# Transformer block with two attentions, product-key experts, state-space and gated convolution

A Trainium2 kernel in Tile, and a series of changes to it. Each change is traced through the code, then its result is given.

The kernel runs 512 tokens as four tiles of 128 through attention mixers, an expert layer with gathered rows (`peer`), and a state-space and convolution block (`block_c`). TensorE does products and transposes into eight PSUM banks. These carry the tags `mm` and `sb` with two slots each, and `p0`, `p1`, `a0` and `a1` with one each. VectorE and ScalarE empty the banks, apply norms, softmax and gates, and split some operands into high and low parts. Tiles come from tagged pools, and a tag's slot is given out again once its earlier tile has been read. Semaphores and slot waits are generated from these tile accesses.

## The inputs

The reference program's inputs, by name, type and shape:

~~~text
x: float32 [1, 512, 1024]
norm1_g: float32 [1, 1024]
w_in: float32 [1, 1024, 4352]
na_rpb: float32 [1, 8, 15, 31]
gqa_q_norm_g: float32 [1, 64]
gqa_k_norm_g: float32 [1, 64]
w_proj_a: float32 [1, 512, 1024]
w_proj_b: float32 [1, 512, 1024]
w_out: float32 [1, 1024, 1024]
norm2_g: float32 [1, 1024]
peer_w_q: float32 [1, 1024, 2048]
peer_sub_keys: float32 [1, 8, 2, 128, 128]
peer_u: float32 [1, 16384, 1024]
peer_v: float32 [1, 16384, 1024]
norm_f_g: float32 [1024]
p_2: float32 [1, 1, 512, 256]
norm_pre_2: float32 [1, 1024]
norm_post_2: float32 [1, 1024]
w_in_2: float32 [1, 1024, 6416]
ssd_conv_w_2: float32 [1, 4, 1280]
ssd_conv_b_2: float32 [1, 1280]
dt_bias_2: float32 [1, 16]
a_log_2: float32 [1, 16]
d_skip_2: float32 [1, 16]
ssd_norm_2: float32 [1, 1024]
sc_conv_w_2: float32 [1, 3, 1024]
w_out_2: float32 [1, 2048, 1024]
w_ple_gate_2: float32 [1, 1024, 1024]
w_ple_proj_2: float32 [1, 256, 1024]
~~~

## The kernel

This version passes the check below. Parts that the changes do not touch are left out, as marked.

~~~python
from contextlib import ExitStack
from itertools import chain
import numpy as np
import concourse.bass as bass
from concourse import mybir
from concourse.masks import make_identity
F32 = mybir.dt.float32
F32R = mybir.dt.float32r
BF16 = mybir.dt.bfloat16
I32 = mybir.dt.int32
U32 = mybir.dt.uint32
AF = mybir.ActivationFunctionType
OP = mybir.AluOpType
AX = mybir.AxisListType
P = 128
S = 512
D = 1024
NT = 4
EPS = 1e-6
BIG = -3.0e38
def _blocks(w, nb):
    return np.ascontiguousarray(w.reshape(8, P, nb, P).transpose(2, 1, 0, 3))
def _moving(w, n):
    k, c = w.shape
    kk = 1024 // n
    w = w.reshape(k // (kk * P), kk, P, c // n, n).transpose(3, 0, 2, 1, 4)
    return np.ascontiguousarray(w)
def _col(v):
    return np.ascontiguousarray(v.reshape(-1, P).T)
def _swap():
    return np.concatenate([np.arange(16, 32), np.arange(0, 16), np.arange(48, 64), np.arange(32, 48)])
def _tables():
# ... lines 33 to 39 left out
    rope = np.stack([np.tile(cos.T, (2, 1)), np.tile(sin.T, (2, 1))], 1)
# ... lines 41 to 52 left out
def _na_bias(rpb):
    c = np.arange(64)
    cs = np.clip(c - 8, 0, 48)
    inw = (c[None, :] >= cs[:, None]) & (c[None, :] < cs[:, None] + 16)
    dc = np.clip(c[None, :] - c[:, None], -15, 15) + 15
    out = np.full((2, 64, 8, 14, 64), BIG, dtype=rpb.dtype)
    for r2 in range(2):
        for dl in range(14):
            dr = dl + 1 - r2
            g = rpb[:, dr, :][:, dc]
            out[r2, :, :, dl, :] = np.where(inw[:, None, :], g.transpose(1, 0, 2), np.asarray(BIG, rpb.dtype))
    return np.ascontiguousarray(out.reshape(P, 8, 14 * 64))
def layout(inp):
# ... lines 66 to 93 left out
    a["gqk"] = np.ascontiguousarray(np.tile(np.stack([gq, gq[sw], gk, gk[sw]], 1), (2, 1)))
# ... lines 95 to 97 left out
    a["wdt"] = np.ascontiguousarray(w2[:, 1280:1296].reshape(8, P, 16).transpose(1, 0, 2))
    a["cw"] = np.ascontiguousarray(g("ssd_conv_w_2").reshape(4, 10, P).transpose(2, 1, 0))
    a["cb"] = _col(g("ssd_conv_b_2"))
    a["scw"] = np.ascontiguousarray(g("sc_conv_w_2").reshape(3, 8, P).transpose(2, 1, 0))
    a["heads"] = np.ascontiguousarray(np.stack([g("dt_bias_2"), g("a_log_2")]))
    a["dsk"] = _col(np.repeat(g("d_skip_2"), 64))
    a["ssn"] = _col(g("ssd_norm_2"))
    a["wo2"] = _moving(g("w_out_2"), 512)
    a["wpg"] = _moving(g("w_ple_gate_2"), 512)
# ... lines 107 to 111 left out
def program(tc, a, out):
    nc = tc.nc
    V, A, T, G, SP = nc.vector, nc.scalar, nc.tensor, nc.gpsimd, nc.sync
    first, rest = [0], [1, 2, 3]
    NG = 256
    with ExitStack() as ctx:
        cst = ctx.enter_context(tc.tile_pool(name="cst", bufs=1))
        wp = ctx.enter_context(tc.tile_pool(name="wp", bufs=4))
        gathering = ctx.enter_context(ExitStack())
        keep = ctx.enter_context(tc.tile_pool(name="keep", bufs=1))
        sm = ctx.enter_context(tc.tile_pool(name="sm", bufs=6))
        ps = ctx.enter_context(tc.tile_pool(name="ps", bufs=1, space=bass.MemoryType.PSUM))
        def const(name, shape, src, pool=None):
            t = (pool or cst).tile(shape, F32, tag=name, name=name)
            SP.dma_start(t, src)
            return t
        turns, turn = {"y": ["p0"]}, {}
        def bank(name, tag="mm"):
            if tag in turns:
                turn[tag] = turn.get(tag, -1) + 1
                tag = turns[tag][turn[tag] % len(turns[tag])]
            return ps.tile([P, 512], F32, tag=tag, name=name, bufs=2 if tag in ("mm", "sb") else 1)
        def wtile(src, n):
            t = wp.tile([P, 1024 // n, n], F32, tag="w", name="w")
            SP.dma_start(t, src)
            return t
        def col(name, n=1, tag=None):
            return sm.tile([P, n], F32, tag=tag or f"c{n}", name=name)
        eps = cst.tile([P, 1], F32, tag="eps", name="eps")
        V.memset(eps, EPS)
        ones = cst.tile([P, P], F32, tag="ones", name="ones")
        V.memset(ones, 1.0)
        idn = cst.tile([P, P], F32, tag="idn", name="idn")
        make_identity(nc, idn)
        two = cst.tile([P, 3, 64], F32, tag="two", name="two")
# ... lines 147 to 149 left out
        xres = keep.tile([P, NT, D], F32, tag="xres", name="xres")
        xn, pre = {}, {}
        HALVES = [slice(0, 512), slice(512, 1024)]
        def root(ss, name, tag="hf"):
            r = sm.tile([P, 1], F32, tag=tag + "1", name="r" + name)
            V.tensor_tensor(r, ss[:, 0:1], ss[:, 1:2], op=OP.add)
            A.activation(r, r, AF.Sqrt, bias=eps, scale=1.0 / D)
            V.reciprocal(r, r)
            return r
        def transpose4(dst, src):
            b = bank("tr")
            for i in range(4):
                T.transpose(b[:, i * P:(i + 1) * P], src[:, i * P:(i + 1) * P], idn)
            A.copy(dst, b.rearrange("p (a t) -> p a t", a=4))
        hk_idx, hk_gate, hk_f = {}, {}, {}
        def peer(t, gp, grp, summed=(0, 1)):
            xnp = lp.tile([P, D], F32, tag="xnp", name="xnp")
            V.scalar_tensor_tensor(xnp, xres[:, t, :], xn[t], row[0], op0=OP.mult, op1=OP.mult)
            acc = {(i, k): ps.tile([P, 512], F32, tag=f"{'ap'[k]}{i}", name="acc") for k in summed for i in range(2)}
            own = None
            for e0 in range(0, P, grp):
                gs = []
                act = sm.tile([P, grp], F32, tag="act", name="act", bufs=4)
                for e in range(e0, e0 + grp):
                    g = gp.tile([P, 2, D], F32, tag="g", name="g")
# ... lines 175 to 180 left out
                hid = sm.tile([P, grp], F32, tag="hid", name="hid", bufs=4)
                V.tensor_tensor(hid, act, hk_gate[t][:, e0:e0 + grp], op=OP.mult)
                dg = lp.tile([P, grp, 64], F32, tag="dg", name="dg", bufs=3)
# ... lines 184 to 195 left out
                if len(summed) == 1:
                    k = 1 - summed[0]
                    for j, g in enumerate(gs):
                        if own is None:
                            own = gp.tile([P, 512], F32, tag="own", name="own", bufs=1)
                            V.tensor_scalar(own, g[:, 1, HALVES[k]], hid[:, 0:1], None, op0=OP.mult)
                        else:
                            V.scalar_tensor_tensor(own, g[:, 1, HALVES[k]], hid[:, j:j + 1], own, op0=OP.mult, op1=OP.add)
            if t == NT - 1:
                A.activation(col("rt"), act[:, 0:1], AF.Sqrt, bias=eps, scale=0.0)
            parts = gp.tile([P, 2, D], F32, tag="g", name="parts")
            out = {1 - summed[0]: own}
            for k in summed:
                for i in range(2):
                    (A.copy if i else V.tensor_copy)(parts[:, i, HALVES[k]], acc[i, k])
                out[k] = bank("fold", "sb")
                for i in range(2):
                    T.matmul(out[k], folds[i].rearrange("p a b -> p (a b)"), parts[:, i, HALVES[k]], start=(i == 0), stop=(i == 1))
            acc = [out[0], out[1]]
            xt = xres[:, t, :]
            wx = lp.tile([P, D], F32, tag="xnp", name="wx")
            ss = sm.tile([P, 2, 2], F32, tag="pc2", name="ssf")
# ... lines 218 to 226 left out
            pre[t] = keep.tile([P, 1], F32, tag="pre", name="pre", bufs=2)
            V.tensor_tensor(pre[t], ss[:, 0, 1:2], ss[:, 1, 1:2], op=OP.add)
            V.tensor_scalar(pre[t], pre[t], r, r, op0=OP.mult, op1=OP.mult)
            A.activation(pre[t], pre[t], AF.Sqrt, bias=eps, scale=1.0 / D)
            V.reciprocal(pre[t], pre[t])
        row = []
        def pool(name, bufs=1, side=None):
            return tc.tile_pool(name=name, bufs=bufs, side=side, reuse_waits="tile")
        def halves(pw, w, bufs=2):
            if isinstance(pw, list):
                pw.append(pw.pop(0))
                pw, bufs = pw[-1]
            ww = pw.tile([P, 2] + list(w.shape[1:]), F32R, tag="ww", name="ww", bufs=bufs)
            A.copy(ww[:, 0], w)
            V.tensor_tensor(ww[:, 1], w, ww[:, 0], op=OP.subtract)
            return ww
        PARTS = ((0, 0), (0, 1), (1, 0))
        def rows(src, rhs, b, n, pw=None):
            w = wtile(src, P)
            if pw is None:
                for k in range(8):
                    ins = T.matmul(b[:, :n], w[:, k, :], rhs[:, k, :n], start=(k == 0), stop=(k == 7))
                return ins
            w = halves(pw, w)
            for k in range(8):
                for x, y in PARTS:
                    T.matmul(b[:, :n], w[:, x, k, :], rhs[:, y, k, :n], start=(k + x + y == 0), stop=(k == 7 and x == 1))
# ... lines 254 to 267 left out
        with pool("pa") as pa:
# ... lines 269 to 271 left out
            bd = pa.tile([P, 2, P], F32, tag="bd", name="bd")
            rope = pa.tile([P, 2, S], F32, tag="rope", name="rope")
            rstd = pa.tile([P, S], F32, tag="rstd", name="rstd")
            kv = pa.tile([P, 8, S], F32, tag="kv", name="kv")
            kTa, va = kv[:, 0:4, :], kv[:, 4:8, :]
            kTb = pa.tile([P, 2, S], F32, tag="kTb", name="kTb")
            vb = pa.tile([P, 4, P], F32, tag="vb", name="vb")
            def roped(pw, b, n, t0, gi, dst):
                raw = pw.tile([P, n], F32, tag="raw", name="raw", bufs=1)
                A.copy(raw, b[:, :n])
                sq = pw.tile([P, n], F32, tag="rsq", name="rsq", bufs=1)
# ... lines 283 to 289 left out
                rot = pw.tile([P, n], F32, tag="rot", name="rot", bufs=1)
# ... lines 291 to 294 left out
            with pool("ph") as ph:
                h0 = ph.tile([P, 8, P], F32, tag="h0", name="h0")
                hl = ph.tile([P, 2, 8, P], F32R, tag="hl", name="hl")
                with pool("p0", 2) as pw:
                    hh = pw.tile([P, 2, 8, S], F32R, tag="hh", name="hh", bufs=1)
                    hT = pw.tile([P, 8, S], F32, tag="hT", name="hT", bufs=1)
# ... lines 301 to 308 left out
                    rc = pa.tile([P, NT + 1], F32, tag="rc", name="rc")
# ... lines 310 to 315 left out
                    def keys(w, b):
                        if w is not heads[0]:
                            w = halves(pw, w)
                        for k in range(8):
                            for x, y in PARTS:
                                T.matmul(b, w[:, x, k, :], hh[:, y, k, :], start=(k + x + y == 0), stop=(k == 7 and x == 1))
# ... lines 322 to 332 left out
                    for t in range(NT):
                        dg = pw.tile([P, P], F32, tag="dg", name="dg")
# ... lines 335 to 365 left out
                def mix_rest(tiles, hs):
                    n = len(tiles) * P
                    with pool("p2") as py:
                        yT = py.tile([P, 8, n], F32, tag="yT", name="yT")
                        mT = py.tile([P, 8, n], F32, tag="mT", name="mT")
                        gb = []
                        def gate(i, w, dst):
                            b = bank("ga")
                            rows(w[i], hs, b, n)
                            A.activation(dst[:, i, :], b[:, :n], AF.Tanh, scale=0.5)
                        def spread(u):
                            if u < 8:
                                gate(u, a["wga"], mT)
                            if 12 <= u < 20:
                                if not gb:
                                    gb.append(pa.tile([P, 8, n], F32, tag="kv", name="gb"))
                                gate(u - 12, a["wgb"], gb[0])
                        def put(i, b):
                            A.copy(yT[:, i, :n], b[:, :n])
                        with pool("p2a", 2) as pw:
                            mixers(pw, tiles, hs, put, spread)
                        merge(tiles, yT, mT, gb[0])
                def mix_first(hs, hl):
                    used = [0]
                    def abank():
                        used[0] += 1
                        return ps.tile([P, 512], F32, tag=("p1", "a0", "a1")[used[0] % 3], name="mf")
                    with pool("p2") as py:
                        yT = py.tile([P, 2, 8, P], F32R, tag="yT", name="yT")
                        sg = py.tile([P, 2, D], F32, tag="sg", name="sg")
                        wws = [(py, 3)]
                        held = []
                        def put(i, b):
                            A.copy(yT[:, 0, i, :], b[:, :P])
                            V.tensor_tensor(yT[:, 1, i, :], b[:, :P], yT[:, 0, i, :], op=OP.subtract)
                        def product(b, lhs, k0, src, start, stop):
                            w = halves(wws, wtile(src, 512))
                            for j in range(2):
                                for x, y in PARTS:
                                    T.matmul(b, lhs[:, x, k0 + j, :], w[:, y, j, :], start=start and j + x + y == 0,
                                             stop=stop and j == 1 and x == 1)
                        def gates(u):
                            kind, half, part = u // 4, u // 2 % 2, u % 2
                            if part == 0:
                                held.append(abank())
                            for i in (2 * part, 2 * part + 1):
                                product(held[-1], hl, 2 * i, a["wgm"][kind, half, i], i == 0, i == 3)
                            if part == 1:
                                A.activation(sg[:, kind, HALVES[half]], held[-1], AF.Tanh, scale=rc[:, NT:])
                        with pool("p2a", 2) as pw:
                            mixers(pw, first, hs, put, gates)
                        for kind in range(2):
                            for half in range(2):
                                b = abank() if kind == 0 else bank("pj", "sb")
                                for i in range(2):
                                    product(b, yT, 4 * kind + 2 * i, a["wpm"][kind, half, i], i == 0, i == 1)
                                o = sg[:, kind, HALVES[half]]
                                V.scalar_tensor_tensor(o, o, 1.0, b, op0=OP.add, op1=OP.mult)
                        mT = py.tile([P, 2, 8, P], F32R, tag="mT", name="mT")
                        for half in range(2):
                            o = sg[:, 0, HALVES[half]]
                            V.tensor_tensor(o, o, sg[:, 1, HALVES[half]], op=OP.add)
                            b = bank("tr")
                            for j in range(4):
                                T.transpose(b[:, j * P:(j + 1) * P], o[:, j * P:(j + 1) * P], idn)
                            b3 = b.rearrange("p (a t) -> p a t", a=4)
                            hi, lo = (mT[:, x, 4 * half:4 * half + 4, :] for x in range(2))
                            A.copy(hi, b3)
                            V.tensor_tensor(lo, b3, hi, op=OP.subtract)
                        bs = [abank() for _ in range(2)]
                        for i in range(4):
                            for half in range(2):
                                product(bs[half], mT, 2 * i, a["wout"][half, i], i == 0, i == 3)
                        for half in range(2):
                            xs = xres[:, 0, HALVES[half]]
                            V.scalar_tensor_tensor(xs, bs[half], 0.5, xs, op0=OP.mult, op1=OP.add)
                def mixers(pw, tiles, hs, put, beside):
# ... lines 443 to 449 left out
                    def project(kind, c):
                        b = bank("q")
                        own = kind and nt == 1
                        q = pw.tile([P, n], F32, tag=f"q{c}" if own else "q", name="qT", bufs=1 if own else 2)
# ... lines 454 to 456 left out
                        else:
                            A.activation(q[:, :n], b[:, :n], AF.Copy, scale=0.125)
                            for s in range(2):
                                tab = pw.tile([P, hi - lo], F32, tag="nab", name="nab", bufs=2)
                                SP.dma_start(tab, a["nab"][:, 2 * c + s, lo:hi])
                                tabs[c, s] = tab
                        qs[kind, c] = q
                    def scores(kind, c, i):
                        t, q = tiles[i], qs[kind, c]
                        bb = []
                        for s in range(2):
                            r = slice(64 * s, 64 * s + 64)
                            b = bank("s", "sb")
                            keys = kTb[r, c // 2, :] if kind else kTa[r, c, :]
                            T.matmul(b, q[r, i * P:(i + 1) * P], keys, start=True, stop=True)
                            bb.append(b)
                        for s in range(2):
                            b = bb[s]
                            p = pw.tile([P, S], F32, tag="s", name="s", bufs=5)
                            mx, nm = col("mx"), col("nm")
                            if kind:
                                V.tensor_reduce(mx, b, axis=AX.X, op=OP.max, negate=True)
                                A.activation(p, b, AF.Exp, bias=mx, accum_out=nm)
                            else:
                                V.tensor_tensor_reduce(p, b, tabs[c, s][:, (6 - 2 * t) * 64 - lo:(14 - 2 * t) * 64 - lo],
                                                       -1.0, -BIG, op0=OP.add, op1=OP.min, accum_out=mx)
                                A.activation(p, p, AF.Exp, bias=mx, scale=-1.0, accum_out=nm)
                            V.reciprocal(nm, nm)
                            if nt == 1:
                                V.tensor_scalar(p, p, nm, None, op0=OP.mult)
                            else:
                                A.activation(p, p, AF.Copy, scale=nm)
                            soft[kind, c, i, s] = p
                    def weigh(kind, c, i):
                        if i == 0:
                            outs[kind, c] = bank("y", "y")
                        pTs = []
                        for s in range(2):
                            prob = soft[kind, c, i, s]
                            b = bank("pT")
                            for k in range(4):
                                T.transpose(b[:, k * P:(k + 1) * P], prob[:, k * P:(k + 1) * P], idn)
                            pT = pw.tile([P, 4, P], F32, tag="pT", name="pT", bufs=2)
                            A.copy(pT, b.rearrange("p (a t) -> p a t", a=4))
                            pTs.append(pT)
                        for k in range(4):
                            for s in range(2):
                                h = 2 * c + s
                                vals = vb[:, k, (c // 2) * 64:(c // 2 + 1) * 64] if kind else va[:, k, h * 64:(h + 1) * 64]
                                T.matmul(outs[kind, c][64 * s:64 * s + 64, i * P:(i + 1) * P], vals, pTs[s][:, k, :],
                                         start=(k == 0), stop=(k == 3), skip_group_check=True)
                        if i == nt - 1:
                            put(4 * kind + c, outs[kind, c])
                    ahead = 2
                    for u in range(len(units) + ahead):
# ... lines 512 to 521 left out
                def merge(tiles, yT, mT, gb):
                    n = len(tiles) * P
                    for d in range(8):
                        w = wtile(a["wproj"][d], P)
                        sg = mT[:, d, :], gb[:, d, :]
                        for j, o in enumerate(sg):
                            b = bank("pj", "sb")
                            for k in range(4):
                                T.matmul(b[:, :n], w[:, 4 * j + k, :], yT[:, 4 * j + k, :n], start=(k == 0), stop=(k == 3))
                            V.scalar_tensor_tensor(o, o, 1.0, b[:, :n], op0=OP.add, op1=OP.mult)
                        V.tensor_tensor(sg[0], sg[0], sg[1], op=OP.add)
                    for half in range(2):
                        bs = [bank("xo") for _ in tiles]
                        cols(bs, mT, [(i, a["wout"][half, i]) for i in range(4)])
                        for i, t in enumerate(tiles):
                            xs = xres[:, t, half * 512:(half + 1) * 512]
                            V.scalar_tensor_tensor(xs, bs[i], 0.5, xs, op0=OP.mult, op1=OP.add)
                mix_first(h0, hl)
            lp = gathering.enter_context(tc.tile_pool(name="late", bufs=1, side="right", reuse_waits="tile"))
            row += [const(f"row{i}", [P, D], a["rows"][i][None].to_broadcast([P, D]), lp) for i in range(2)]
            iota = lp.tile([P, 16], BF16, tag="iotab", name="iotab")
            V.tensor_copy(iota, const("iota", [P, 16], a["iota"], lp))
            def queries(pw, tiles, steps, after, hook=None):
                n = len(tiles) * P
                subk = pw.tile([P, 16, P], F32, tag="subk", name="subk")
                SP.dma_start(subk, a["subk"])
                xT = pw.tile([P, 8, n], F32, tag="xT", name="xT")
                for i, t in enumerate(tiles):
                    scr = sm.tile([P, D], F32, tag="scr", name="scr", bufs=1)
                    for hf, h in enumerate(HALVES):
                        V.tensor_tensor(scr[:, h], xres[:, t, h], row[0][:, h], op=OP.mult)
                        transpose4(xT[:, 4 * hf:4 * hf + 4, i * P:(i + 1) * P], scr[:, h])
                    xn[t] = keep.tile([P, 1], F32, tag="xn", name="xn", bufs=4)
                    A.activation(scr, xres[:, t, :], AF.Square, accum_out=xn[t])
                    A.activation(xn[t], xn[t], AF.Sqrt, bias=eps, scale=1.0 / D)
                    V.reciprocal(xn[t], xn[t])
                for h0, nh, which in steps:
                    m, t0 = len(which) * P, (which[0] - tiles[0]) * P
                    q = pw.tile([P, 4, n], F32, tag="q", name="q", bufs=2)
                    for j in range(2 * nh):
                        b = bank("pq")
                        rows(a["wq"][2 * h0 + j], xT[:, :, t0:t0 + m], b, m)
                        A.copy(q[:, j, :m], b[:, :m])
                    for i, t in enumerate(which):
                        b = bank("sc", "sb")
                        for j in range(2 * nh):
                            T.matmul(b[:, j * P:(j + 1) * P], q[:, j, i * P:(i + 1) * P], subk[:, 2 * h0 + j, :],
                                     start=True, stop=True)
                        after(t, h0, nh, b[:, :2 * nh * P].rearrange("p (a n) -> p a n", n=P))
            def top8(vals, idx, src):
                V.max(vals[:, 0:8], src)
                V.max_index(idx[:, 0:8], vals[:, 0:8], src)
                V.match_replace(src, vals[:, 0:8], src, BIG)
                V.max(vals[:, 8:16], src)
                V.max_index(idx[:, 8:16], vals[:, 8:16], src)
            def top(pw, t, sc, h0, nh):
                nk, k0 = nh * 16, h0 * 16
                v16 = pw.tile([P, 2, 2, 16], F32, tag="v16", name="v16", bufs=1)[:, :nh]
                i16 = pw.tile([P, 2, 2, 16], U32, tag="i16", name="i16", bufs=1)[:, :nh]
                f16 = pw.tile([P, 2, 2, 16], BF16, tag="f16", name="f16", bufs=1)[:, :nh]
# ... lines 582 to 584 left out
                cand = pw.tile([P, 2, 80], F32, tag="cd", name="cand", bufs=1)[:, :nh]
# ... lines 586 to 591 left out
                bs = pw.tile([P, 2, 16], F32, tag="bs", name="bs", bufs=1)[:, :nh]
                pos = pw.tile([P, 2, 16], U32, tag="pos", name="pos", bufs=1)[:, :nh]
# ... lines 594 to 596 left out
                ru = pw.tile([P, 32], U32, tag="ru", name="ru", bufs=1)[:, :nk]
                fs = [pw.tile([P, 32], BF16, tag=f"rf{i}", name="rf", bufs=1)[:, :nk] for i in range(5)]
# ... lines 599 to 608 left out
                for s, rf in enumerate((ra, rb)):
                    oh = pw.tile([P, 2, 16, 16], BF16, tag="oh", name="oh", bufs=1)[:, :nh]
                    o2 = oh.rearrange("p h r a -> p (h r) a")
                    V.tensor_tensor(o2, rf[:, :, None].to_broadcast([P, nk, 16]),
                                    iota[:, None, :].to_broadcast([P, nk, 16]), op=OP.is_equal)
                    V.tensor_tensor(oh, oh, f16[:, :, s, None, :].to_broadcast([P, nh, 16, 16]), op=OP.mult)
                    pk = pw.tile([P, 32], F32, tag=f"pk{s}", name="pk", bufs=1)[:, :nk]
                    V.tensor_reduce(pk, o2, axis=AX.X, op=OP.add)
                    pick.append(pk)
                if h0 == 0:
                    hk_idx[t] = []
                    hk_f[t] = keep.tile([P, P], F32, tag="idxf", name="idxf", bufs=3)
                    hk_gate[t] = keep.tile([P, P], F32, tag="gate", name="gate", bufs=3)
                idx = hk_f[t][:, k0:k0 + nk]
                V.scalar_tensor_tensor(idx, pick[0], 128.0, pick[1], op0=OP.mult, op1=OP.add)
                ii = keep.tile([P, nk], I32, tag=f"idx{nk}", name="idx", bufs=11 if nk == 32 else 2)
                V.tensor_copy(ii, idx)
                hk_idx[t] += [ii[:, j:j + 1] for j in range(nk)]
                g3 = hk_gate[t][:, k0:k0 + nk].rearrange("p (h r) -> p h r", h=nh)
                V.tensor_tensor(g3, bs, bs[:, :, 0:1].to_broadcast([P, nh, 16]), op=OP.subtract)
                A.activation(bs, g3, AF.Exp)
# ... lines 630 to 633 left out
            def ranked(pt, t, h0, nh, b):
                sc = pt.tile([P, 4, P], F32, tag="sc", name="sc", bufs=2)
                A.activation(sc[:, :2 * nh, :], b, AF.Copy, scale=xn[t])
                top(pt, t, sc, h0, nh)
            with pool("ph") as ph:
                n = S - P
                h2 = ph.tile([P, 8, n], F32, tag="h2", name="h2")
# ... lines 641 to 643 left out
                with pool("pr") as pr, pool("p3") as pw:
                    steps = [(h0, nh, first) for h0, nh in ((0, 1), (1, 1), (2, 2), (4, 2), (6, 2))]
                    queries(pw, first, steps, lambda *x: ranked(pr, *x))
                turns["y"] = ["p0", "p1"]
                with pool("gp0", 6, side="right") as gp:
                    peer(0, gp, 2, (0,))
                    mix_rest(rest, h2)
        with pool("p4") as pw:
            late = rest[1:]
            sc2 = {t: pw.tile([P, 16, P], F32, tag=f"sc{t}", name=f"sc{t}") for t in late}
            def after(t, h0, nh, b):
                if t in late:
                    A.activation(sc2[t][:, 2 * h0:2 * (h0 + nh), :], b, AF.Copy, scale=xn[t])
                    return
                ranked(pw, t, h0, nh, b)
            with pool("p5") as pq:
                queries(pq, rest, [(0, 2, [1])] + [(h, 2, rest) for h in (2, 4, 6)] + [(0, 2, late)], after)
            gp = gathering.enter_context(pool("gp", 6, side="right"))
            peer(1, gp, 2)
            for t in late:
                for part in range(4):
                    top(pw, t, sc2[t][:, 4 * part:4 * part + 4, :], 2 * part, 2)
                peer(t, gp, 2)
        with tc.tile_pool(name="pc", bufs=1) as pc, tc.tile_pool(name="pd", bufs=2) as pd:
            row += [const(f"row{i}", [P, D], a["rows"][i][None].to_broadcast([P, D]), pc) for i in (2, 3)]
            tri = const("tri", [P, P], a["tri"], pc)
            seg = const("seg", [P, P], a["seg"], pc)
            wdt = const("wdt", [P, 8, 16], a["wdt"], pc)
            cw = const("cw", [P, 10, 4], a["cw"], pc)
            cbias = const("cb", [P, 10], a["cb"], pc)
            scw = const("scw", [P, 8, 3], a["scw"], pc)
            hd = const("hd", [P, 2, 16], a["heads"][None].to_broadcast([P, 2, 16]), pc)
            dsk = const("dsk", [P, 8], a["dsk"], pc)
            ssn = const("ssn", [P, 8], a["ssn"], pc)
            A.activation(hd[:, 1, :], hd[:, 1, :], AF.Exp)
            for half in (cw, cbias, ssn):
                V.tensor_scalar(half, half, 0.5, None, op0=OP.mult)
            st = pc.tile([P, 8, 64], F32, tag="st", name="st")
            halo = pc.tile([P, 10, 3], F32, tag="halo", name="halo")
            halo2 = pc.tile([P, 8, 2], F32, tag="halo2", name="halo2")
            V.memset(halo, 0.0)
            V.memset(halo2, 0.0)
            wd = pc.tile([P, 2, 8, 16], F32R, tag="wd", name="wd")
            A.copy(wd[:, 0], wdt)
            V.tensor_tensor(wd[:, 1], wdt, wd[:, 0], op=OP.subtract)
            def parted(dst, src):
                for hf in range(2):
                    b = bank("tr")
                    for j in range(4):
                        T.transpose(b[:, j * P:(j + 1) * P], src[:, hf * 512 + j * P:hf * 512 + (j + 1) * P], idn)
                    b3 = b.rearrange("p (a t) -> p a t", a=4)
                    hi, lo = (dst[:, x, 4 * hf:4 * hf + 4, :] for x in range(2))
                    A.copy(hi, b3)
                    V.tensor_tensor(lo, b3, hi, op=OP.subtract)
            def block_c(tiles, px=None):
                n = len(tiles) * P
                last = tiles[-1] == NT - 1
                tags = ["p1", "a0", "a1"] if last else ["sb"]
                if last:
                    turns["mm"] = ["mm", "mm", "p0"]
                used = [0]
                def sbank(name):
                    used[0] += 1
                    return bank(name, tags[used[0] % len(tags)])
                wws = [(pc, 2), (pc, 2)] + ([(px, 1)] if px else [])
                yc = px and px.tile([P, 2, 16, NG], F32R, tag="yc", name="yc")
                pp = px and px.tile([P, len(tiles), D], F32, tag="pp", name="pp")
                def embedded(half):
                    wpj = wtile(a["wpp"][half, 0], 512)
                    for i, t in enumerate(tiles):
                        pT = pd.tile([P, 2, P], F32, tag="raw", name="pT")
                        SP.dma_start(pT, a["pT"][:, :, t * P:(t + 1) * P])
                        b = bank("pp", "sb")
                        for k in range(2):
                            T.matmul(b, pT[:, k, :], wpj[:, k, :], start=(k == 0), stop=(k == 1))
                        yield b
# ... lines 720 to 723 left out
                hT2 = pc.tile([P, 2, 8, NG], F32R, tag="hT2", name="hT2")
                for i, t in enumerate(tiles):
                    scr = sm.tile([P, D], F32, tag="scr", name="scr", bufs=1)
# ... lines 727 to 729 left out
                xsT = pc.tile([P, 10, NG], F32, tag="xsT", name="xsT")
                for c in range(10):
                    b = bank("xbc")
                    rows(a["w2"][c], hT2, b, n, wws)
                    raw = pd.tile([P, 3 + NG], F32, tag="raw", name="raw")
                    V.tensor_copy(raw[:, 0:3], halo[:, c, :])
                    A.copy(raw[:, 3:3 + n], b[:, :n])
                    V.tensor_copy(halo[:, c, :], raw[:, n:n + 3])
                    o = xsT[:, c, :n]
                    V.tensor_scalar(o, raw[:, 0:n], cw[:, c, 0:1], cbias[:, c:c + 1], op0=OP.mult, op1=OP.add)
                    for j in range(1, 4):
                        V.scalar_tensor_tensor(o, raw[:, j:j + n], cw[:, c, j:j + 1], o, op0=OP.mult, op1=OP.add)
                    A.activation(raw[:, :n], o, AF.Tanh)
                    V.scalar_tensor_tensor(o, raw[:, :n], 1.0, o, op0=OP.add, op1=OP.mult)
                bT, cT = xsT[:, 8, :], xsT[:, 9, :]
                ycat = pc.tile([P, 16, NG], F32, tag="ycat", name="ycat")
                for c in range(8):
                    b = bank("z")
                    rows(a["w2"][10 + c], hT2, b, n, wws)
                    A.activation(ycat[:, c, :n], b[:, :n], AF.Tanh, scale=0.5)
                    V.scalar_tensor_tensor(ycat[:, c, :n], ycat[:, c, :n], 1.0, b[:, :n], op0=OP.add, op1=OP.mult)
                for i, t in enumerate(tiles):
                    tk = slice(i * P, (i + 1) * P)
                    b = sbank("dt")
# ... lines 754 to 771 left out
                    adt = pd.tile([P, 16], F32, tag="adt", name="adt")
# ... lines 773 to 776 left out
                    at = pd.tile([P, 32], F32, tag="at", name="at")
# ... lines 778 to 783 left out
                    xd = pd.tile([P, 16, 64], F32, tag="xd", name="xd", bufs=1)
# ... lines 785 to 793 left out
                    bc = pd.tile([P, 3, P], F32, tag="bc", name="bc")
# ... lines 795 to 798 left out
                    cs = pd.tile([P, 8, P], F32, tag="cs", name="cs", bufs=1)
                    ms = []
                    for hf in range(2):
                        m = pd.tile([P, 8, P], F32, tag="m", name="m")
# ... lines 803 to 821 left out
                    yz = pd.tile([P, 8, P], F32, tag="yz", name="yz", bufs=1)
                    for hf in range(2):
# ... lines 824 to 830 left out
                        for j in range(4):
                            c = 4 * hf + j
                            V.scalar_tensor_tensor(yz[:, c, :], xsT[:, c, tk], dsk[:, c:c + 1], b[:, j * P:(j + 1) * P],
                                                   op0=OP.mult, op1=OP.add)
                    V.tensor_tensor(yz, yz, ycat[:, 0:8, tk], op=OP.mult)
                    V.tensor_tensor(xd, xd, dec[:, :, None].to_broadcast([P, 16, 64]), op=OP.mult)
                    b = sbank("st")
# ... lines 838 to 842 left out
                    if t == 0:
                        V.tensor_copy(st, b3)
                    else:
                        for g in range(2):
                            gr = slice(64 * g, 64 * g + 64)
# ... lines 848 to 850 left out
                    sq = pd.tile([P, 8, P], F32, tag="m", name="sq")
# ... lines 852 to 854 left out
                        for j in range(4):
                            T.matmul(b[:, g * P:(g + 1) * P], ones, sq[:, 4 * g + j, :], start=(j == 0), stop=(j == 3))
                    rs = pd.tile([P, 2, P], F32, tag="rs", name="rs", bufs=1)
                    A.activation(rs, b[:, :2 * P].rearrange("p (g t) -> p g t", g=2), AF.Sqrt, bias=eps, scale=0.25 / 512)
                    V.reciprocal(rs, rs)
                    for c in range(8):
                        V.scalar_tensor_tensor(ycat[:, c, tk], yz[:, c, :], ssn[:, c:c + 1], rs[:, c // 4, :],
                                               op0=OP.mult, op1=OP.mult)
                    if px:
                        A.copy(yc[:, 0, 0:8, tk], ycat[:, 0:8, tk])
                        V.tensor_tensor(yc[:, 1, 0:8, tk], ycat[:, 0:8, tk], yc[:, 0, 0:8, tk], op=OP.subtract)
                for c in range(8):
                    bb = {}
                    for j in (0, 2, 3, 1):
                        bb[j] = bank("sc4", "mm" if j in (0, 3) else "sb")
                        rows(a["w2"][18 + 8 * j + c], hT2, bb[j], n, wws)
                    bh, bbm, bcm, bz = (bb[j] for j in range(4))
                    hs = pd.tile([P, NG], F32, tag="hs", name="hs")
                    A.copy(hs[:, :n], bh[:, :n])
                    v = pd.tile([P, 2 + NG], F32, tag="raw", name="v")
                    V.tensor_copy(v[:, 0:2], halo2[:, c, :])
                    V.tensor_tensor(v[:, 2:2 + n], hs[:, :n], bcm[:, :n], op=OP.mult)
                    V.tensor_copy(halo2[:, c, :], v[:, n:n + 2])
                    o = ycat[:, 8 + c, :n]
                    V.tensor_scalar(o, v[:, 0:n], scw[:, c, 0:1], None, op0=OP.mult)
                    for j in range(1, 3):
                        V.scalar_tensor_tensor(o, v[:, j:j + n], scw[:, c, j:j + 1], o, op0=OP.mult, op1=OP.add)
                    A.activation(hs[:, :n], bz[:, :n], AF.Tanh, scale=0.5)
                    V.tensor_tensor(o, o, bbm[:, :n], op=OP.mult)
                    V.scalar_tensor_tensor(hs[:, :n], hs[:, :n], 1.0, bz[:, :n], op0=OP.add, op1=OP.mult)
                    V.scalar_tensor_tensor(o, o, 0.5, hs[:, :n], op0=OP.mult, op1=OP.mult)
                    if px:
                        A.copy(yc[:, 0, 8 + c, :n], o)
                        V.tensor_tensor(yc[:, 1, 8 + c, :n], o, yc[:, 0, 8 + c, :n], op=OP.subtract)
                mix = pc.tile([P, 2, D], F32, tag="xsT", name="mix")
                sums = [sm.tile([P, 2], F32, tag="hf2", name="sums") for _ in tiles]
                for half in range(2):
                    if px and half:
                        A.activation(col("rt"), sums[0][:, 0:1], AF.Sqrt)
                    bs = [bank("mix") for _ in tiles]
                    order = [(m + 4) % 8 for m in range(8)]
                    cols(bs, ycat if px is None else yc, [(m, a["wo2"][half, m]) for m in order], None if px is None else wws)
                    for i in range(len(tiles)):
                        h = HALVES[half]
                        sq = pd.tile([P, 512], F32, tag="m", name="sq")
                        A.activation(sq, bs[i], AF.Square, accum_out=sums[i][:, half:half + 1])
                        V.tensor_tensor(mix[:, i, h], bs[i], row[3][:, h], op=OP.mult)
                x4T = pc.tile([P, 2, 8, NG], F32R, tag="hT2", name="x4T")
# ... lines 903 to 907 left out
                for half in range(2):
                    hsl = slice(half * 512, half * 512 + 512)
                    bs = [bank("pg") for _ in tiles]
                    cols(bs, x4T, [(i, a["wpg"][half, i]) for i in range(4)], wws)
                    emb = embedded(half) if px is None else (pp[:, i, hsl] for i in range(len(tiles)))
                    for i, (t, b) in enumerate(zip(tiles, emb)):
                        gt = pd.tile([P, 512], F32, tag="m", name="gt")
                        A.activation(gt, bs[i], AF.Tanh, scale=0.5)
                        V.scalar_tensor_tensor(gt, gt, 1.0, b, op0=OP.add, op1=OP.mult)
                        V.scalar_tensor_tensor(gt, gt, 0.5, xres[:, t, hsl], op0=OP.mult, op1=OP.add)
# ... lines 918 to 922 left out
def kernel(**inputs):
# ... lines 924 to 929 left out
    for name, v in arrays.items():
        aps[name] = nc.dram_tensor(f"in_{name}", v.shape, mybir.dt.from_np(v.dtype), kind="ExternalInput").ap()
    out = nc.dram_tensor("out_0", (S, D), F32, kind="ExternalOutput").ap()
# ... lines 933 to 937 left out
~~~

## The check

Each version is built for the chip and then run in the instruction-level simulator with its race detector on. The run must end, and the outputs must be finite and agree with the reference within bounds. A version can fail by a data race (a PSUM bank conflict among them), a semaphore race, a deadlock, NaN or inf, wrong values, a read of memory that it has not written, or a refusal by the build. The simulator fills memory that was never written with NaN and refuses most reads of bytes that still belong to an earlier tile. Tile gives a tile its slot at its first write; tiles of one tag take their slots in the order in which the code first writes them, while other ready work may be reordered; a deadlock over slots is found when the kernel is built.

## Change 1, to the kernel above

~~~diff
--- before.py
+++ after.py
@@ -621,7 +621,7 @@
                     hk_gate[t] = keep.tile([P, P], F32, tag="gate", name="gate", bufs=3)
                 idx = hk_f[t][:, k0:k0 + nk]
                 V.scalar_tensor_tensor(idx, pick[0], 128.0, pick[1], op0=OP.mult, op1=OP.add)
-                ii = keep.tile([P, nk], I32, tag=f"idx{nk}", name="idx", bufs=11 if nk == 32 else 2)
+                ii = keep.tile([P, nk], I32, tag=f"idx{nk}", name="idx", bufs={16: 2, 32: 7, 64: 4}[nk])
                 V.tensor_copy(ii, idx)
                 hk_idx[t] += [ii[:, j:j + 1] for j in range(nk)]
                 g3 = hk_gate[t][:, k0:k0 + nk].rearrange("p (h r) -> p h r", h=nh)
~~~

The slot count of each `idx{nk}` tag in `keep` now comes from a table keyed by `nk`, which gives the 32-wide tiles seven slots where they had eleven. Two things are to be checked: whether each `idx32` tile that reuses a slot is written after the `peer` call that reads that slot's earlier indices, and whether every `nk` that reaches `top` is a key of the table.

`top` writes one `ii` per call and files its columns under `hk_idx[t]`, the list of token tile `t`. With `nh` of 2 its tag is `idx32`. Token tile 0 has three such steps, `(2, 2)`, `(4, 2)` and `(6, 2)`. Tile 1 has four through `after`, and tiles 2 and 3 have four each from the `part` loop. That makes 15 index tiles on seven slots.

The first seven, of token tiles 0 and 1, fill the slots. The 8th is written for tile 2, and `peer(0, gp, 2, (0,))` and `peer(1, gp, 2)` both stand before it. The 12th is written for tile 3, after the loop's `peer(t, gp, 2)` for tile 2. Each reuse therefore waits only on reads that come earlier in the code, and no circle can form.

`nk` is `nh * 16`. The steps for tile 0 pass 1 or 2, while the later queries and the `part` loop pass 2. So `nk` is 16 or 32, both keys of the table, and 64 is never looked up. `idx16` keeps two slots for its two tiles. `idx32` shrinks from 1408 to 896 bytes per partition.

Verdict: it passes the check.

Result: the version passed the check.

## Change 2, to the kernel above

~~~diff
--- before.py
+++ after.py
@@ -125,7 +125,7 @@
             t = (pool or cst).tile(shape, F32, tag=name, name=name)
             SP.dma_start(t, src)
             return t
-        turns, turn = {"y": ["p0"]}, {}
+        turns, turn = {"mm": ["mm", "mm", "p0"]}, {}
         def bank(name, tag="mm"):
             if tag in turns:
                 turn[tag] = turn.get(tag, -1) + 1
@@ -489,7 +489,7 @@
                             soft[kind, c, i, s] = p
                     def weigh(kind, c, i):
                         if i == 0:
-                            outs[kind, c] = bank("y", "y")
+                            outs[kind, c] = bank("y")
                         pTs = []
                         for s in range(2):
                             prob = soft[kind, c, i, s]
@@ -644,7 +644,7 @@
                 with pool("pr") as pr, pool("p3") as pw:
                     steps = [(h0, nh, first) for h0, nh in ((0, 1), (1, 1), (2, 2), (4, 2), (6, 2))]
                     queries(pw, first, steps, lambda *x: ranked(pr, *x))
-                turns["y"] = ["p0", "p1"]
+                turns["mm"] = ["mm", "mm", "p0", "p1"]
                 with pool("gp0", 6, side="right") as gp:
                     peer(0, gp, 2, (0,))
                     mix_rest(rest, h2)
@@ -658,6 +658,7 @@
                 ranked(pw, t, h0, nh, b)
             with pool("p5") as pq:
                 queries(pq, rest, [(0, 2, [1])] + [(h, 2, rest) for h in (2, 4, 6)] + [(0, 2, late)], after)
+            turns["mm"] = ["mm"]
             gp = gathering.enter_context(pool("gp", 6, side="right"))
             peer(1, gp, 2)
             for t in late:
@@ -699,8 +700,7 @@
                 n = len(tiles) * P
                 last = tiles[-1] == NT - 1
                 tags = ["p1", "a0", "a1"] if last else ["sb"]
-                if last:
-                    turns["mm"] = ["mm", "mm", "p0"]
+                turns["mm"] = ["mm", "mm", "p0"] if last else ["mm"]
                 used = [0]
                 def sbank(name):
                     used[0] += 1
~~~

The rotation over `p0` and `p1` moves from tag `y` to tag `mm`, and `weigh` takes its output bank from `mm`. Two things are to be checked: whether an output bank of `weigh` on `p0` or `p1` is emptied by `put` before any bank it depends on gets the same tag, and whether `p0` and `p1` are out of the rotation wherever `peer` uses them as `acc`.

`put` is called at `i == nt - 1`, and `mix_rest` has `nt` 3, so the bank from `bank("y")` stays open over three `weigh` calls. Each takes two `pT` banks from the same four turns, `mm, mm, p0, p1`, and `p1` has one slot. A `kind` 0 column takes 1 + 6 + 1 turns plus its gates, so gates shift the phase, and outputs come to the single-slot `p0` or `p1`.

Take one on `p1`; one on `p0` goes alike. The `pT` banks of `i` 0 get `mm` twice and a gate's `ga` gets `p0`. With `ahead = 2`, the next column's `project` follows: its `q` gets `p1`, and `rows` must wait for the output to be emptied. The `pT` banks of `i` 1 get `mm` twice. The eighth turn, `p1` again, is a `pT` of `i` 2, with or without another gate first. It is written after `q`; `q` waits for the output; the output waits for that `pT`. Without `q`, `scores` cannot free the two `nab` slots either.

`peer(0, gp, 2, (0,))` takes only `a0` and `a1` as `acc`, and `turns["mm"] = ["mm"]` precedes `peer(1, gp, 2)`, so `acc` is not involved.

Verdict: it deadlocks.

Result: the version deadlocked.

~~~text
DeadlockException: Deadlock detected!
Tile q_3655 (needed by I-3659, InstMatmult from kernel.py::248) is waiting for a slot of tag 'p1' of pool 'ps' (bufs=1); all of that tag's slots are held by y_3620.
Tile nab_3843 (needed by I-3844, InstDMACopy from kernel.py::461) is waiting for a slot of tag 'nab' (without tag= or offset=, a tile's tag is its name) of pool 'p2a' (bufs=2); all of that tag's slots are held by nab_3668, nab_3670.
Tile w_3941 (needed by I-3942, InstDMACopy from kernel.py::136) is waiting for a slot of tag 'w' (without tag= or offset=, a tile's tag is its name) of pool 'wp' (bufs=4); all of that tag's slots are held by w_3657, w_3819, w_3832, w_3888.
If the tiles on a line above must be live at the same time, raise bufs= for their tag or give some of them another tag.
[cut]
~~~

## Change 3, to the kernel above

~~~diff
--- before.py
+++ after.py
@@ -699,8 +699,7 @@
                 n = len(tiles) * P
                 last = tiles[-1] == NT - 1
                 tags = ["p1", "a0", "a1"] if last else ["sb"]
-                if last:
-                    turns["mm"] = ["mm", "mm", "p0"]
+                turns["mm"] = ["mm", "mm", "p0"] if last else ["mm"]
                 used = [0]
                 def sbank(name):
                     used[0] += 1
~~~

`block_c` now sets `turns["mm"]` on every call, to a one-entry list unless the call holds the last tile. Two things are to be checked: whether the `mm` banks live together in the last call fit two `mm` slots and one `p0` slot at any starting value of `turn["mm"]`, and whether the one-entry list gives earlier calls the same two-slot tag.

The list `mm, mm, p0` names two slots of `mm` and one of `p0`. Any three consecutive turns hold `mm` twice and `p0` once, whatever value `turn["mm"]` starts from, so three consecutive banks always have a slot each. Trouble needs a bank that stays open over three later turns.

With `NG = 256` a call has at most two tiles, so `bank("mix")` and `bank("pg")` open two banks each, and their loops read both. In the `sc4` step `bb[0]` and `bb[3]` are consecutive `mm` turns, while `bb[2]` and `bb[1]` go to `sb`; all four are read within that step. `xbc`, `z` and the `tr` of `parted` open one bank per step. `dt` and `st` come from `sbank`, on `p1`, `a0` and `a1`. A shifted start only changes which of two open banks, if any, is on `p0`. The `acc` uses of `p0` in `peer` all come earlier.

In earlier calls the index is taken modulo 1, so `bank` gets `"mm"` back. `tag in ("mm", "sb")` then gives `bufs=2`, the same tag and count as with no `mm` key in `turns`.

Verdict: it passes the check.

Result: the version passed the check.

## Change 4, to the kernel above

~~~diff
--- before.py
+++ after.py
@@ -746,8 +746,7 @@
                 for c in range(8):
                     b = bank("z")
                     rows(a["w2"][10 + c], hT2, b, n, wws)
-                    A.activation(ycat[:, c, :n], b[:, :n], AF.Tanh, scale=0.5)
-                    V.scalar_tensor_tensor(ycat[:, c, :n], ycat[:, c, :n], 1.0, b[:, :n], op0=OP.add, op1=OP.mult)
+                    A.activation(ycat[:, c, :n], b[:, :n], AF.Silu)
                 for i, t in enumerate(tiles):
                     tk = slice(i * P, (i + 1) * P)
                     b = sbank("dt")
@@ -855,7 +854,7 @@
                         for j in range(4):
                             T.matmul(b[:, g * P:(g + 1) * P], ones, sq[:, 4 * g + j, :], start=(j == 0), stop=(j == 3))
                     rs = pd.tile([P, 2, P], F32, tag="rs", name="rs", bufs=1)
-                    A.activation(rs, b[:, :2 * P].rearrange("p (g t) -> p g t", g=2), AF.Sqrt, bias=eps, scale=0.25 / 512)
+                    A.activation(rs, b[:, :2 * P].rearrange("p (g t) -> p g t", g=2), AF.Sqrt, bias=eps, scale=1.0 / 512)
                     V.reciprocal(rs, rs)
                     for c in range(8):
                         V.scalar_tensor_tensor(ycat[:, c, tk], yz[:, c, :], ssn[:, c:c + 1], rs[:, c // 4, :],
@@ -879,10 +878,9 @@
                     V.tensor_scalar(o, v[:, 0:n], scw[:, c, 0:1], None, op0=OP.mult)
                     for j in range(1, 3):
                         V.scalar_tensor_tensor(o, v[:, j:j + n], scw[:, c, j:j + 1], o, op0=OP.mult, op1=OP.add)
-                    A.activation(hs[:, :n], bz[:, :n], AF.Tanh, scale=0.5)
+                    A.activation(hs[:, :n], bz[:, :n], AF.Silu)
                     V.tensor_tensor(o, o, bbm[:, :n], op=OP.mult)
-                    V.scalar_tensor_tensor(hs[:, :n], hs[:, :n], 1.0, bz[:, :n], op0=OP.add, op1=OP.mult)
-                    V.scalar_tensor_tensor(o, o, 0.5, hs[:, :n], op0=OP.mult, op1=OP.mult)
+                    V.tensor_tensor(o, o, hs[:, :n], op=OP.mult)
                     if px:
                         A.copy(yc[:, 0, 8 + c, :n], o)
                         V.tensor_tensor(yc[:, 1, 8 + c, :n], o, yc[:, 0, 8 + c, :n], op=OP.subtract)
~~~

The `z` and `bz` gates use `AF.Silu` in place of the `Tanh` forms, and the `Sqrt` scale for `rs` becomes `1.0 / 512`. Two things are to be checked: whether `ssn`, as scaled before `block_c`, matches the new size of `yz` and `rs` when `ycat` is written, and whether `o` times the new `hs` equals the product that the removed lines formed.

The loop `for half in (cw, cbias, ssn):` still multiplies `ssn` by 0.5 before `block_c`. The removed `z` gate formed `(tanh(z/2) + 1) * z`, which is twice silu(z). Call the correctly gated value Y: `yz` was 2Y. The scale `0.25 / 512` took the factor 4 out of the squares, so `rs` was 1/sqrt(mean(Y²) + eps), and the halved `ssn` took the remaining 2 out of `yz`.

Now `AF.Silu` gives `ycat` silu(z), so `yz` is Y. The scale `1.0 / 512` gives the same `rs` as before. The write of `ycat[:, c, tk]` therefore forms Y times half of `ssn` times `rs`, which is half the right value in chunks 0 to 7.

For `bz`, the removed lines formed `o * 0.5 * (2 * silu(bz))`, which is `o * silu(bz)`. The new `V.tensor_tensor` forms exactly that product, so chunks 8 to 15 are right. The error is thus no common factor of `ycat`: the `wo2` product adds a halved state-space part to a full convolution part, and the output is wrong.

Verdict: it gives wrong values.

Result: the version gave wrong values.

~~~text
output 0 (1, 512, 1024): relative error 2.283e-01 (under 2e-2 is asked for); farthest at (0, 157, 750): -3.5088067054748535 for -1.875928521156311
~~~

## Change 5, on top of change 3

~~~diff
--- before.py
+++ after.py
@@ -676,8 +676,6 @@
             dsk = const("dsk", [P, 8], a["dsk"], pc)
             ssn = const("ssn", [P, 8], a["ssn"], pc)
             A.activation(hd[:, 1, :], hd[:, 1, :], AF.Exp)
-            for half in (cw, cbias, ssn):
-                V.tensor_scalar(half, half, 0.5, None, op0=OP.mult)
             st = pc.tile([P, 8, 64], F32, tag="st", name="st")
             halo = pc.tile([P, 10, 3], F32, tag="halo", name="halo")
             halo2 = pc.tile([P, 8, 2], F32, tag="halo2", name="halo2")
@@ -735,11 +733,10 @@
                     A.copy(raw[:, 3:3 + n], b[:, :n])
                     V.tensor_copy(halo[:, c, :], raw[:, n:n + 3])
                     o = xsT[:, c, :n]
-                    V.tensor_scalar(o, raw[:, 0:n], cw[:, c, 0:1], cbias[:, c:c + 1], op0=OP.mult, op1=OP.add)
+                    V.tensor_scalar(o, raw[:, 0:n], cw[:, c, 0:1], None, op0=OP.mult)
                     for j in range(1, 4):
                         V.scalar_tensor_tensor(o, raw[:, j:j + n], cw[:, c, j:j + 1], o, op0=OP.mult, op1=OP.add)
-                    A.activation(raw[:, :n], o, AF.Tanh)
-                    V.scalar_tensor_tensor(o, raw[:, :n], 1.0, o, op0=OP.add, op1=OP.mult)
+                    A.activation(o, o, AF.Silu, bias=cbias[:, c:c + 1])
                 bT, cT = xsT[:, 8, :], xsT[:, 9, :]
                 ycat = pc.tile([P, 16, NG], F32, tag="ycat", name="ycat")
                 for c in range(8):
~~~

The loop that halves `cw`, `cbias` and `ssn` is removed, and the convolution's gate becomes one `AF.Silu` with `cbias` as its bias. Two things are to be checked: whether `xsT` gets the same values from the unhalved `cw` and `cbias`, and whether the unhalved `ssn` matches the size of `yz` and the `Sqrt` scale of `rs` when `ycat` is written.

Let h be the convolution plus its bias. In the version it starts from, halved `cw` and `cbias` made `o` equal to h/2, and the next two lines formed `(tanh(h/2) + 1) * h/2`, which is silu(h). Now `cw` is whole and `o` holds the convolution without bias. The Trainium skill's page "ScalarE: Activation LUTs" gives an ACTIVATE as func(scale * in + bias), so `AF.Silu` with `bias=cbias[:, c:c + 1]` writes silu(h). `xsT` keeps its values.

The `z` loop is untouched: `Tanh` at `scale=0.5`, plus 1, times `b`, is twice silu(z). With Y for the correctly gated value, `yz` is 2Y. The scale `0.25 / 512` cancels the 4 in the squares, so `rs` is 1/sqrt(mean(Y²) + eps). The factor 2 in `yz` itself was removed only by the halved `ssn`.

With the loop gone, `ycat[:, c, tk]` becomes 2Y times the whole `ssn` times `rs`, twice the right value in chunks 0 to 7. Chunks 8 to 15 do not use `ssn` and keep their size, so the `wo2` product mixes the two parts in the wrong proportion.

Verdict: it gives wrong values.

Result: the version gave wrong values.

~~~text
output 0 (1, 512, 1024): relative error 1.704e-01 (under 2e-2 is asked for); farthest at (0, 240, 30): 2.0217015743255615 for 3.335007667541504
~~~
